# A change to a kernel

A Trainium2 kernel in Tile. Each change is traced through the code before it is run; then its result is given, and at the end why.

## The inputs

From the reference program:

~~~python
D_MODEL = 1024
BATCH = 1
SEQ = 512
DEPTH = 1
CHUNK = 64
N_MEM = 256
A_HEADS = 8
A_HEAD_DIM = 64
A_WIDTH = A_HEADS * A_HEAD_DIM
DECAY_LORA = 64
AAA_LORA = 64
GATE_LORA = 128
LNX_EPS = 64e-5
B_BLOCKS = 8
B_WIDTH = 512
B_BLOCK_DIM = B_WIDTH // B_BLOCKS
B_CONV = 4
LRU_C = 8.0
X_HEADS = 4
X_HEAD_DIM = D_MODEL // X_HEADS
D_FF = 2816
FFN_CONV = 3
NORM_EPS = 1e-6
RWKV_COLS = 3 * A_WIDTH + DECAY_LORA + AAA_LORA + GATE_LORA
P_IN = RWKV_COLS + 2 * B_WIDTH + 2 * D_MODEL
kernel_name = "hybrid_rwkv7_rglru_gated_block"
~~~

The reference program's inputs, by name, type and shape:

~~~text
x: float32 [1, 512, 1024]
mem: float32 [1, 256, 1024]
norm_mix_g: float32 [1, 1024]
w_in: float32 [1, 1024, 4864]
b_in: float32 [1, 4864]
mu_shift: float32 [1, 1792]
w0: float32 [1, 512]
w_lora_up: float32 [1, 64, 512]
a0: float32 [1, 512]
a_lora_up: float32 [1, 64, 512]
g_lora_up: float32 [1, 128, 512]
k_k: float32 [1, 512]
k_a: float32 [1, 512]
r_k: float32 [1, 8, 64]
lnx_g: float32 [1, 512]
lnx_b: float32 [1, 512]
w_branch_a: float32 [1, 512, 1024]
conv_b_w: float32 [1, 4, 512]
conv_b_b: float32 [1, 512]
w_rg_a: float32 [1, 8, 64, 64]
b_rg_a: float32 [1, 512]
w_rg_x: float32 [1, 8, 64, 64]
b_rg_x: float32 [1, 512]
lru_lambda: float32 [1, 512]
w_branch_b: float32 [1, 512, 1024]
w_mix_out: float32 [1, 1024, 1024]
norm_x_g: float32 [1, 1024]
norm_mem_g: float32 [1, 1024]
w_cq: float32 [1, 1024, 1024]
w_ckv: float32 [1, 1024, 2048]
w_co: float32 [1, 1024, 1024]
norm_ffn_g: float32 [1, 1024]
w_ffn_in: float32 [1, 1024, 5632]
ffn_conv_w: float32 [1, 3, 2816]
ffn_conv_b: float32 [1, 2816]
w_ffn_out: float32 [1, 2816, 1024]
norm_final_g: float32 [1024]
~~~

## The kernel

This version passes the check below. Parts that the changes do not touch are left out, as marked.

~~~python
import math
from contextlib import ExitStack
import concourse.bass as bass
import concourse.tile as tile
from concourse import mybir
from concourse._compat import with_exitstack
F32 = mybir.dt.float32
F32R = mybir.dt.float32r
AF = mybir.ActivationFunctionType
ALU = mybir.AluOpType
AX = mybir.AxisListType
PSUM = bass.MemoryType.PSUM
DRAM = bass.MemoryType.DRAM
P = 128
T = 512
D = 1024
KB = D // P
NMEM = 256
NH = 8
HD = 64
NC = T // HD
NPAIR = NH // 2
FB = 2816 // P
C0 = math.exp(-0.5)
IN_RWKV = [12, 13, 4, 5, 0, 1, 8, 9, 6, 7, 2, 3, 10, 11]
IN_REST = [22, 23, 24, 25, 26, 27, 28, 29, 30, 31, 32, 33, 34, 35, 36, 37, 14, 15, 16, 17, 18, 19, 20, 21]
NEARLY = 3
IN_ORDER = IN_RWKV + IN_REST
PV_LAYOUT = [
# ... lines 30 to 33 left out
PV = {}
# ... lines 35 to 38 left out
NPV = _o
NCONST = 2 * P + T + P
@with_exitstack
def hybrid_block_kernel(ctx: ExitStack, tc: tile.TileContext, xT_d, mT_d, pv_d, cst_d, win_d, wk_d, wv_d,
                        lup_d, gup_d, rga_d, rgx_d, wba_d, wbb_d, wmix_d, wq_d, wo_d, wfi_d, wfo_d, out_d):
    nc = tc.nc
    V, S, PE = nc.vector, nc.scalar, nc.tensor
    wp = ctx.enter_context(tc.tile_pool(name="wp", bufs=3))
    cp = ctx.enter_context(tc.tile_pool(name="cp", bufs=1))
    big = ctx.enter_context(tc.tile_pool(name="big", bufs=1))
    pmm = ctx.enter_context(tc.tile_pool(name="pmm", bufs=3, space=PSUM))
    prg_ctx = ExitStack()
    prg = prg_ctx.enter_context(tc.tile_pool(name="prg", bufs=1, space=PSUM))
    prw_ctx = ExitStack()
    prw = prw_ctx.enter_context(tc.tile_pool(name="prw", bufs=4, space=PSUM))
    dr = ctx.enter_context(tc.tile_pool(name="dr", bufs=1, space=DRAM))
    def mm_ps(name):
        return pmm.tile([P, T], F32, tag="mm", name=name)
    def rw_ps(name, pool=None, tag="rw", **kw):
        return (pool or prw).tile([P, T], F32, tag=tag, name=name, **kw)
    pv = cp.tile([P, NPV], F32, name="pv")
    cst = cp.tile([P, NCONST], F32, name="cst")
# ... lines 61 to 63 left out
    scmask = cst[:, 2 * P + T:]
    def par(name, i, n=1):
        o = PV[name][0]
        return pv[:, o + i:o + i + n]
    def parall(name):
        o, w = PV[name]
        return pv[:, o:o + w]
    wdma = []
    def stream(dram, name, between=None, order=None):
        for g in order or range(dram.shape[0]):
            with tc.high_priority():
                raw = wp.tile([P, 1024], F32, tag="wr", name=f"{name}_r{g}", bufs=4)
                n = 1024 if between is None else 512
                for o in range(0, 1024, n):
# ... lines 78 to 81 left out
                    elif len(wdma) == 1:
                        tc.add_manual_dep(ins.ins, wdma[0].ins.name, mybir.DependencyInfo(
                            mybir.DependencyClass.NoSync, mybir.DependencyReason.DATA), reason="order of the loads")
                between = None
                wdma.append(ins)
                hi = wp.tile([P, 1024], F32R, tag="wh", name=f"{name}_h{g}")
                lo = wp.tile([P, 1024], F32R, tag="wl", name=f"{name}_l{g}")
                for o in range(0, 1024, n):
                    S.copy(hi[:, o:o + n], raw[:, o:o + n])
                    V.tensor_tensor(lo[:, o:o + n], raw[:, o:o + n], hi[:, o:o + n].bitcast(F32), ALU.subtract)
            yield hi, lo
    def stream_quarters(srcs, name):
        for g in range(0, len(srcs), 2):
            with tc.high_priority():
                raw = wp.tile([P, 1024], F32, tag="wr", name=f"{name}_r{g // 2}", bufs=4)
                for i in range(2):
                    wdma.append(nc.sync.dma_start(raw[:, i * T:(i + 1) * T], srcs[g + i]))
                hi = wp.tile([P, 1024], F32R, tag="wh", name=f"{name}_h{g // 2}")
                lo = wp.tile([P, 1024], F32R, tag="wl", name=f"{name}_l{g // 2}")
                S.copy(hi, raw)
                V.tensor_tensor(lo, raw, hi.bitcast(F32), ALU.subtract)
            for i in range(2):
                sl = slice(i * T, (i + 1) * T)
                yield hi[:, sl], lo[:, sl]
    class Units:
        def __init__(self, dram, name, order=None):
            self.dram, self.name, self.it, self.left = dram, name, None, 0
            self.order = order
        def fill(self, between=None):
            if self.it is None:
                self.it = stream(self.dram, self.name, between, self.order)
            self.hi, self.lo = next(self.it)
            self.left, self.i = 8, 0
        def next(self):
            if self.left == 0:
                self.fill()
            i = self.i
            self.i += 1
            self.left -= 1
            return self.hi[:, i * P:(i + 1) * P], self.lo[:, i * P:(i + 1) * P]
    def sum_exact(ps, blocks, src, pool, tag, name, **kw):
        hi = pool.tile(list(src.shape), F32R, tag=tag, name=f"{name}_h", **kw)
        lo = pool.tile(list(src.shape), F32R, tag=tag, name=f"{name}_l", **kw)
        S.copy(hi, src)
        V.tensor_tensor(lo, src, hi.bitcast(F32), ALU.subtract)
        PE.matmul(ps, blocks, hi, start=True, stop=False)
        PE.matmul(ps, blocks, lo, start=False, stop=True)
    def mm3(ps, lh, ll, rh, rl, start, stop, **kw):
        PE.matmul(ps, lh, rh, start=start, stop=False, **kw)
        PE.matmul(ps, lh, rl, start=False, stop=False, **kw)
        PE.matmul(ps, ll, rh, start=False, stop=stop, **kw)
    def dense(ps, units, rhs, nkb):
        for kb in range(nkb):
            wh, wl = units.next()
            rh, rl = rhs(kb)
            mm3(ps, wh, wl, rh, rl, kb == 0, kb == nkb - 1)
    class Split:
        def __init__(self, name):
            self.t = [big.tile([P, KB, T], F32R, tag=f"act16_{i}", name=f"{name}_{i}") for i in range(2)]
        def __getitem__(self, key):
            return self.t[key[1]][(key[0],) + tuple(key[2:])]
    eps = cp.tile([P, 4], F32, name="eps")
    ones = cp.tile([P, P], F32, name="ones")
    V.memset(ones, 1.0)
    bonesr = cp.tile([P, P], F32R, name="bonesr")
# ... lines 147 to 150 left out
    def ln_exp_set():
        return tc.keep_in_program_order(S.preload_act_table_set("natural_log_exp_and_others"))
    def rsqrt(out, src, scale, bias, load=True):
        if load:
            ins = ln_exp_set()
            with tc.issue_after(ins.ins):
                S.activation(out, src, AF.Ln, scale=scale, bias=bias)
                S.activation(out, out, AF.Exp, scale=-0.5)
        else:
            S.activation(out, src, AF.Ln, scale=scale, bias=bias)
            S.activation(out, out, AF.Exp, scale=-0.5)
    class Tables:
        SETS = {AF.Ln: "natural_log_exp_and_others", AF.Exp: "natural_log_exp_and_others",
                AF.Sigmoid: "sigmoid_and_others", AF.Tanh: "sigmoid_and_others",
                AF.Gelu_apprx_tanh: "gelu_apprx_tanh_and_others"}
        def __init__(self):
            self.last = self.set = None
        def queue(self, f):
            if self.last is None:
                self.last = tc.keep_in_program_order(f())
            else:
                with tc.issue_after(self.last.ins):
                    self.last = f()
        def __call__(self, out, src, func, **kw):
            if self.SETS[func] != self.set:
                self.set = self.SETS[func]
                self.queue(lambda: S.preload_act_table_set(self.set))
            self.queue(lambda: S.activation(out, src, func, **kw))
        def rsqrt(self, out, src, scale, bias):
            self(out, src, AF.Ln, scale=scale, bias=bias)
            self(out, out, AF.Exp, scale=-0.5)
    def newton(y, v, t, scale, bias):
        V.tensor_scalar(t, v, scale, bias, ALU.mult, ALU.add)
        V.tensor_tensor(t, t, y, ALU.mult)
        V.tensor_tensor(t, t, y, ALU.mult)
        V.tensor_scalar(t, t, -0.5, 1.5, ALU.mult, ALU.add)
        V.tensor_tensor(y, y, t, ALU.mult)
    def rstd_bc(out, ssq, n, pool=None, scratch=None, load=True, **kw):
        ps = rw_ps("rs_ps", pool, **kw)
        PE.matmul(ps[:, :n], ones, ssq, start=True, stop=True)
        rsqrt(out, ps[:, :n], 1.0 / D, eps[:, 0:1], load)
        if scratch is not None:
            newton(out, ps[:, :n], scratch, 1.0 / D, 1e-6)
    dK = dr.tile([KB, P, NMEM], F32, name="dK")
    dV = dr.tile([2, P, D], F32, name="dV")
    h2 = Split("hT2")
    with tc.tile_pool(name="p0", bufs=1, reuse_waits="tile") as p0:
        ln_exp_set()
        mraw = p0.tile([P, KB, NMEM], F32, name="mraw")
        xraw = p0.tile([P, KB, T], F32, name="xraw")
        def load_m(q):
            with tc.high_priority():
                tc.keep_in_program_order(
                    nc.sync.dma_start(mraw[:, 2 * q:2 * q + 2, :], mT_d[:, 2 * q:2 * q + 2, :]))
# ... lines 205 to 208 left out
        m2 = p0.tile([P, 2, KB, NMEM], F32R, name="m2")
        mss = p0.tile([P, NMEM], F32, name="mss")
        msq = [p0.tile([P, NMEM], F32, tag="msq", name=f"msq{k}", bufs=2) for k in range(KB)]
# ... lines 212 to 220 left out
        rm = p0.tile([P, NMEM], F32, name="rm")
        rmt = p0.tile([P, NMEM], F32, name="rmt")
        rstd_bc(rm, mss, NMEM, scratch=rmt)
        rmc = p0.tile([P, 2], F32, name="rmc")
# ... lines 225 to 229 left out
        for m in range(KB):
# ... lines 231 to 235 left out
            kt = p0.tile([P, NMEM], F32, tag="kt", name=f"kt{m}", bufs=4)
            V.tensor_tensor(kt, ps[:, :NMEM], rm, ALU.mult)
            nc.gpsimd.dma_start(dK[m], kt)
        xss = p0.tile([P, T], F32, name="xss")
        for k in range(KB):
            if k == 0:
                S.activation(xss, xraw[:, k, :], AF.Square)
            else:
                xsq = p0.tile([P, T], F32, tag="xsq", name=f"xsq{k}", bufs=2)
                S.activation(xsq, xraw[:, k, :], AF.Square)
                V.tensor_tensor(xss, xss, xsq, ALU.add)
        def x_norm():
            rx = p0.tile([P, T], F32, name="rx")
            rstd_bc(rx, xss, T, prg, tag="rg")
            for k in range(KB):
                hf32 = p0.tile([P, T], F32, tag="hf32", name=f"hf32_{k}", bufs=2)
                V.scalar_tensor_tensor(hf32, xraw[:, k, :], par("nmix", k), rx, ALU.mult, ALU.mult)
                S.copy(h2[:, 0, k, :], hf32)
                V.tensor_tensor(h2[:, 1, k, :], hf32, h2[:, 0, k, :].bitcast(F32), ALU.subtract)
        st = stream(wv_d, "wv")
        for hf in range(2):
# ... lines 257 to 267 left out
            for i in range(2):
                vt = p0.tile([P, T], F32, tag="vt", name=f"vt{hf}_{i}", bufs=2)
# ... lines 270 to 273 left out
        dp = cp.tile([P, 80], F32, name="dp")
# ... lines 275 to 315 left out
    dG = dr.tile([16, P, T], F32, name="dG")
    dBo = dr.tile([4, P, T], F32, name="dBo")
    dM = dr.tile([NH * NC, HD, HD], F32, name="dM")
    dZ = dr.tile([2, NH * NC, 32, 32], F32, name="dZ")
    dZt = dr.tile([NH * NC, 32, 32], F32, name="dZt")
    def quarter(m, r, c):
        return wfi_d[2 * m + r - 1, :, (c - 1) * T:c * T]
    NQ = 2
    SLOT = {"s1": 0, "s2": 1, "s4": 2, "s3": 3}
    dS = [dr.tile([NQ, P, 4, T], F32, name=f"dS{b}") for b in range(FB // NQ)]
    def w_sums():
        for b in range(FB // NQ):
            def a(r, c):
                w = wfi_d[2 * NQ * b:2 * NQ * (b + 1)].rearrange("(n r) p f -> r p n f", r=2)
                return w[r - 1, :, :, (c - 1) * T:c * T]
            def s(name):
                return dS[b][:, :, SLOT[name], :].rearrange("n p f -> p n f")
            def put(out, src, **kw):
                tc.keep_in_program_order(nc.gpsimd.dma_start(out, src, **kw))
            put(s("s1"), a(2, 1))
            put(s("s3"), a(2, 1))
            put(s("s1"), a(2, 2), accum_op=ALU.add)
            put(s("s3"), a(1, 1), accum_op=ALU.add)
            put(s("s2"), s("s1"))
            put(s("s2"), a(1, 1), accum_op=ALU.add)
            put(s("s4"), s("s2"))
            put(s("s4"), a(1, 2), accum_op=ALU.add)
    pa_ctx = ExitStack()
    pa = pa_ctx.enter_context(tc.tile_pool(name="pa", bufs=1, reuse_waits="tile"))
    BZ = pa.tile([P, NPAIR * NC, P], F32, tag="AR", name="BZ")
    KBt = big.tile([P, NPAIR, 2 * NC + 1, HD], F32, tag="x16", name="KBt")
    vT = pa.tile([P, NPAIR, T], F32, name="vT")
    AK = pa.tile([P, 2, NPAIR * NC, P], F32, tag="SC", name="AK")
    PC = pa.tile([P, NPAIR, NC], F32, name="PC")
    tp_ctx = ExitStack()
    tp = tp_ctx.enter_context(tc.tile_pool(name="tp", bufs=1, reuse_waits="tile"))
    rg = tp.tile([P, 2, 4, P], F32, name="rg")
    nc.gpsimd.memset(rg, 0.0)
    w_sums()
    for i, dd in enumerate((rga_d, rgx_d)):
        for e in range(2):
            with tc.issue_after(wdma[-1].ins):
                nc.sync.dma_start(rg[e * HD:(e + 1) * HD, i, :, e * HD:(e + 1) * HD],
                                  dd.rearrange("(b e) i j -> e i b j", e=2)[e])
    sgx = tp.tile([P, T], F32, name="sgx")
    pp_ctx = ExitStack()
    pp = pp_ctx.enter_context(tc.tile_pool(name="pp", bufs=1, reuse_waits="tile"))
    lraw = [pp.tile([P, T], F32, tag="pk", name=f"lraw{i}", bufs=2) for i in range(2)]
    lhi = pp.tile([P, 2, T], F32R, name="lhi")
    llo = pp.tile([P, T], F32R, name="llo")
    half = (slice(0, HD), slice(HD, P))
    for i in range(2):
        with tc.issue_after(wdma[-1].ins):
            nc.sync.dma_start(lraw[i], lup_d[i])
    uin = Units(win_d, "win")
    def inproj(i):
        ps = mm_ps(f"in_ps{i}")
        dense(ps, uin, lambda kb: (h2[:, 0, kb, :], h2[:, 1, kb, :]), KB)
        return ps
    def evac_shift(ps, blk, out):
        q = pp.tile([P, T], F32, tag="q", name=f"q{blk}", bufs=2)
        V.tensor_copy(q[:, 0:1], qb[:, blk:blk + 1])
        S.activation(q[:, 1:T], ps[:, 0:T - 1], AF.Identity, scale=par("mu", blk), bias=par("b_in", blk))
        V.scalar_tensor_tensor(out, ps, omu[:, blk:blk + 1], q, ALU.mult, ALU.add)
    tab = Tables()
    twpa = pp.tile([P, T], F32, tag="pr", name="twpa", bufs=2)
    evac_shift(inproj(12), 12, twpa)
    tab(twpa[0:64, :], twpa[0:64, :], AF.Tanh)
    pwa = [pp.tile([P, T], F32R, name=f"pwa{i}") for i in range(2)]
# ... lines 385 to 393 left out
    def prep(j):
        sl = slice(j * P, (j + 1) * P)
        psw, psa = rw_ps(f"psw{j}"), rw_ps(f"psa{j}")
        for i, ps in enumerate((psw, psa)):
# ... lines 398 to 400 left out
        L = pp.tile([P, T], F32, tag="L", name=f"L{j}")
        tab(L, psw, AF.Sigmoid, bias=par("w0", j))
        at = pp.tile([P, T], F32, tag="at", name=f"at{j}")
        tab(at, psa, AF.Sigmoid, bias=par("a0", j))
        V.tensor_tensor_scan(L, smask, L, 0.0, ALU.mult, ALU.add)
        Pp = pp.tile([P, NC, HD + 1], F32, tag="Pp", name=f"Pp{j}")
        V.memset(Pp[:, :, 0:1], 1.0)
        tab(Pp[:, :, 1:], L.rearrange("p (c t) -> p c t", t=HD), AF.Exp, scale=-C0)
        tab(L, L, AF.Exp, scale=C0)
        V.tensor_copy(PC[:, j, :], Pp[:, :, HD])
        return at, L, Pp
    def prep2(j, pk, pr, at, Pi, Pp):
        c3 = lambda a: a.rearrange("p (c t) -> p c t", t=HD)
        kk = pp.tile([P, T], F32, tag="kk", name=f"kk{j}")
        S.activation(kk, pk, AF.Copy, scale=par("k_k", j))
        sq = pp.tile([P, T], F32, tag="q", name=f"sq{j}", bufs=2)
        S.activation(sq, kk, AF.Square)
        ps = rw_ps(f"ss{j}")
        PE.matmul(ps, bones, sq, start=True, stop=True)
# ... lines 420 to 427 left out
        S.activation(at, at, AF.Identity, scale=par("k_a", j), bias=oka[:, j:j + 1])
# ... lines 429 to 434 left out
    def bonus(j, pk, pr):
        V.scalar_tensor_tensor(pr, pr, par("r_k", j), pk, ALU.mult, ALU.mult)
        ps = rw_ps(f"bo{j}")
        PE.matmul(ps, bones, pr, start=True, stop=True)
        V.tensor_tensor(pr, ps, vT[:, j, :], ALU.mult)
        S.activation(pr, pr, AF.Identity, bias=par("lnx_b", j))
        nc.scalar.dma_start(dBo[j], pr)
    def kb_cols(j, e, c):
        return KBt[half[e], j, 2 * c + 1 - e:2 * c + 3 - e, :].rearrange("p a t -> p (a t)")
# ... lines 444 to 459 left out
    def gate_block(b):
        ps = inproj(22 + b)
        sg = tp.tile([P, T], F32, tag="st", name=f"gs{b}", bufs=2)
        tab(sg, ps, AF.Sigmoid, bias=par("b_in", 22 + b))
        nc.scalar.dma_start(dG[b], sg)
    for jp in range(2):
        js = (2 * jp, 2 * jp + 1)
        pks, prs = {}, {}
        for j in js:
            pks[j] = pp.tile([P, T], F32, tag="pk", name=f"pk{j}", bufs=2)
            evac_shift(inproj(4 + j), 4 + j, pks[j])
        for j in js:
            prs[j] = pp.tile([P, T], F32, tag="pr", name=f"pr{j}", bufs=2)
# ... lines 473 to 485 left out
    pq = pq_ctx.enter_context(tc.tile_pool(name="pq", bufs=1, reuse_waits="tile"))
    YB = pq.tile([P, 4, T], F32, name="YB")
    with tc.tile_pool(name="pz", bufs=1, reuse_waits="tile") as pz:
        Nm = pz.tile([P, 32, 32], F32, name="Nm")
        Zt = pz.tile([P, 32, 32], F32, name="Zt")
        Zn = pz.tile([P, 32, 32], F32, name="Zn")
        zz = pz.tile([P, 31 * 31], F32, name="zz")
# ... lines 493 to 508 left out
    pz = pz_ctx.enter_context(tc.tile_pool(name="pza", bufs=1, reuse_waits="tile"))
    ZA = pz.tile([P, 2, 32, 32], F32, name="ZA")
# ... lines 511 to 517 left out
    for g in range(4):
# ... lines 519 to 525 left out
        Hs = pz.tile([P, 16, 32], F32, tag="Hs", name=f"Hs{g}", bufs=2)
# ... lines 527 to 541 left out
    pch = pch_ctx.enter_context(tc.tile_pool(name="pch", bufs=1, space=PSUM, reuse_waits="tile"))
    ch_ctx = ExitStack()
    ch = ch_ctx.enter_context(tc.tile_pool(name="ch", bufs=1, reuse_waits="tile"))
    gup = ch.tile([P, T], F32, name="gup")
# ... lines 546 to 549 left out
    def ch_ps(name, tag):
        return pch.tile([P, T], F32, tag=tag, name=name)
    def rows_v(c):
        UV = ch.tile([P, 2, NPAIR, HD], F32, tag="UV", name=f"UV{c}", bufs=2)
        ps = ch_ps(f"vr{c}", "kv")
# ... lines 555 to 563 left out
        vm = ch.tile([P, NPAIR], F32, tag="vm", name=f"vm{c}", bufs=2)
# ... lines 565 to 570 left out
    def rows_kb(c):
        KBr = ch.tile([P, 2, NPAIR, HD], F32, tag="KBr", name=f"KBr{c}", bufs=2)
        for e in range(2):
            ps = ch_ps(f"kbr{c}_{e}", ("kv", "s")[e])
            for j in range(NPAIR):
                PE.transpose(ps[:, j * HD:(j + 1) * HD], kb_cols(j, e, c), ident[half[e], half[e]])
            S.copy(KBr[:, e], j3(ps[:, 0:256]))
        return KBr
    def pc_b(c):
        return PC[:, :, c].unsqueeze(2).to_broadcast([P, NPAIR, HD])
    def chunk(c, UV, KBr, SP):
# ... lines 582 to 588 left out
        Xs = ch.tile([P, NPAIR, HD], F32, tag="Xs", name=f"Xs{c}", bufs=2)
# ... lines 590 to 615 left out
        if not last:
            nKB = rows_kb(c + 1)
            Sn = ch.tile([P, NPAIR, HD], F32, tag="Sn", name=f"Sn{c}", bufs=2)
# ... lines 619 to 625 left out
        if c < NC - 2:
            SP = ch.tile([P, NPAIR, HD], F32, tag="SP", name=f"SP{c}", bufs=2)
# ... lines 628 to 638 left out
    ya2 = pa.tile([P, 2, 4, T], F32R, tag="AR", name="ya2")
    def group_norm(hf, jp, ps, psg):
        n = T // 2
        ts = slice(hf * n, (hf + 1) * n)
        js = slice(2 * jp, 2 * jp + 2)
        nm = f"{hf}_{jp}"
        bo = ch.tile([P, 2, n], F32, tag="bo", name=f"bo{nm}", bufs=2)
        nc.scalar.dma_start(bo, dBo[js, :, ts].rearrange("j p t -> p j t"))
        y2 = ch.tile([P, 2, n], F32, tag="y2", name=f"y2{nm}", bufs=2)
# ... lines 648 to 659 left out
        V.tensor_tensor(yT[:, js, ts], y2, g3, ALU.mult)
    def split_ya(hf, jp):
        ts = slice(hf * 256, (hf + 1) * 256)
        js = slice(2 * jp, 2 * jp + 2)
        S.copy(ya2[:, 0, js, ts], yT[:, js, ts])
        V.tensor_tensor(ya2[:, 1, js, ts], yT[:, js, ts], ya2[:, 0, js, ts].bitcast(F32), ALU.subtract)
    def px_gates(b):
        ps = inproj(14 + b)
        xb = tp.tile([P, T], F32, tag="xb", name=f"xb{b}", bufs=2)
        S.activation(xb, ps, AF.Identity, scale=par("cbw", 12 + b), bias=cbias[:, b:b + 1])
# ... lines 670 to 677 left out
        ga = tp.tile([P, T], F32, tag="ga", name=f"ga{b}", bufs=2)
        gx = tp.tile([P, T], F32, tag="gx", name=f"gx{b}", bufs=2)
        tab(ga, psa, AF.Sigmoid, bias=par("b_ga", b))
        tab(gx, psx, AF.Sigmoid, bias=par("b_gx", b))
        V.tensor_tensor(xb, xb, gx, ALU.mult)
        tab(gx, ga, AF.Tanh, scale=c4[:, b:b + 1])
        return b, xb, ga, gx
    def px_scan(b, xb, ga, gx):
        tab(ga, ga, AF.Exp, scale=c8[:, b:b + 1])
        tab(gx, gx, AF.Ln, bias=eps[:, 2:3])
        tab(gx, gx, AF.Exp, scale=0.5)
        V.scalar_tensor_tensor(gx, ga, 1.0, gx, ALU.add, ALU.mult)
        V.memset(gx[:, 0:1], 1.0)
        V.tensor_tensor(xb, xb, gx, ALU.mult)
        V.tensor_tensor_scan(YB[:, b, :], ga, xb, 0.0, ALU.mult, ALU.add)
    def py_block(b):
        ps = inproj(18 + b)
        ge = tp.tile([P, T], F32, tag="st", name=f"ge{b}", bufs=2)
        with tc.high_priority():
            tab(ge, ps, AF.Gelu_apprx_tanh, bias=par("b_in", 18 + b))
            V.tensor_tensor(YB[:, b, :], YB[:, b, :], ge, ALU.mult)
# ... lines 699 to 720 left out
    yb2 = big.tile([P, 2, 4, T], F32R, tag="act16_0", name="yb2")
    mB = big.tile([P, KB, T], F32, tag="act16_1", name="mB")
# ... lines 723 to 728 left out
    for m in range(KB):
        gb = tp.tile([P, T], F32, tag="st", name=f"gb{m}", bufs=2)
# ... lines 731 to 736 left out
    mg2 = pa.tile([P, 2, KB, T], F32R, tag="SC", name="mg2")
    pm_ctx = ExitStack()
    pm = pm_ctx.enter_context(tc.tile_pool(name="pm", bufs=2, reuse_waits="tile"))
    ua = Units(wba_d, "wba")
    for m in range(KB):
        ga = pm.tile([P, T], F32, tag="ga", name=f"gta{m}")
# ... lines 743 to 749 left out
    xr = big.tile([P, KB, T], F32, tag="x16", name="xr")
    hx = Split("hx")
    ssx = cp.tile([P, T], F32, tag="ssq", name="ssx")
    def residual(ps, m, prev, ssq, hout, gname, pool, first):
        V.tensor_tensor(xr[:, m, :], ps, prev, ALU.add)
        g = par(gname, m)
        S.activation(hout[:, 0, m, :], xr[:, m, :], AF.Identity, scale=g)
        V.scalar_tensor_tensor(hout[:, 1, m, :], xr[:, m, :], g, hout[:, 0, m, :].bitcast(F32),
                               ALU.mult, ALU.subtract)
        if first:
            S.activation(ssq, xr[:, m, :], AF.Square)
        else:
            sq = pool.tile([P, T], F32, tag="rsq", name=f"rsq_{gname}{m}", bufs=2)
            S.activation(sq, xr[:, m, :], AF.Square)
            V.tensor_tensor(ssq, ssq, sq, ALU.add)
    um = Units(wmix_d, "wmix")
    for m in range(KB):
        xin = pm.tile([P, T], F32, tag="xin", name=f"xin{m}")
        nc.scalar.dma_start(xin, xT_d[:, m, :])
        ps = mm_ps(f"mix_ps{m}")
        dense(ps, um, lambda kb: (mg2[:, 0, kb, :], mg2[:, 1, kb, :]), KB)
        residual(ps, m, xin, ssx, hx, "nx", pm, m == 0)
    pm_ctx.close()
    pa_ctx.close()
    prg_ctx.close()
    pb_ctx = ExitStack()
    pb = pb_ctx.enter_context(tc.tile_pool(name="pb", bufs=1, reuse_waits="tile"))
    rxc = pb.tile([P, 4], F32, name="rxc")
    nrx = pb.tile([P, 4], F32, name="nrx")
    pat_ctx = ExitStack()
    pat = pat_ctx.enter_context(tc.tile_pool(name="pat", bufs=1, space=PSUM, reuse_waits="tile"))
    psc = rw_ps("rxc_ps", pat, "sc", bufs=2)
    for i in range(4):
        PE.matmul(psc[:, i:i + 1], ssx[:, i * P:(i + 1) * P], ones[:, 0:1], start=True, stop=True)
# ... lines 784 to 787 left out
    o2 = pb.tile([P, 2, KB, T], F32R, name="o2")
    pk_ctx = ExitStack()
    pk = pk_ctx.enter_context(tc.tile_pool(name="pk", bufs=1, reuse_waits="tile"))
    K2 = pk.tile([P, 2, KB, NMEM], F32R, name="K2")
    V2 = pk.tile([P, 2, 2, D], F32R, name="V2")
    for i in range(2):
        kv = pk.tile([P, 4, NMEM], F32, tag="kv", name=f"kvk{i}")
        ks = slice(4 * i, 4 * i + 4)
        nc.scalar.dma_start(kv, dK[ks].rearrange("m p n -> p m n"))
        S.copy(K2[:, 0, ks], kv)
        V.tensor_tensor(K2[:, 1, ks], kv, K2[:, 0, ks].bitcast(F32), ALU.subtract)
    for i in range(2):
        kv = pk.tile([P, D], F32, tag="kv", name=f"kvv{i}")
        nc.scalar.dma_start(kv, dV[i])
        S.copy(V2[:, 0, i], kv)
        V.tensor_tensor(V2[:, 1, i], kv, V2[:, 0, i].bitcast(F32), ALU.subtract)
    uq = Units(wq_d, "wq")
    def q_head(hd):
        q2 = pk.tile([P, 2, 2, T], F32R, tag="q2", name=f"q2_{hd}", bufs=2)
        for i in range(2):
            ps = mm_ps(f"q_ps{hd}_{i}")
            dense(ps, uq, lambda kb: (hx[:, 0, kb, :], hx[:, 1, kb, :]), KB)
            S.copy(q2[:, 0, i, :], ps)
            V.tensor_tensor(q2[:, 1, i, :], ps, q2[:, 0, i, :].bitcast(F32), ALU.subtract)
        return q2
    def attend(hd, q2):
        prT = pk.tile([P, 2, 2, T], F32R, tag="prT", name=f"prT{hd}", bufs=2)
        prps = [rw_ps(f"prT_ps{hd}_{i}", pat, "prT", bufs=2) for i in range(2)]
        for tt in range(4):
            sl = slice(tt * P, (tt + 1) * P)
            ps = rw_ps(f"sc_ps{hd}_{tt}", pat, "sc", bufs=2)
            for i in range(2):
                kb = 2 * hd + i
                PE.matmul(ps[:, :NMEM], q2[:, 0, i, sl], K2[:, 0, kb, :], start=(i == 0), stop=False)
                PE.matmul(ps[:, :NMEM], q2[:, 0, i, sl], K2[:, 1, kb, :], start=False, stop=False)
                PE.matmul(ps[:, :NMEM], q2[:, 1, i, sl], K2[:, 0, kb, :], start=False, stop=(i == 1))
            st = pk.tile([P, 4], F32, tag="smst", name=f"smst{hd}_{tt}", bufs=4)
            V.tensor_reduce(st[:, 0:1], ps[:, :NMEM], AX.X, ALU.max)
            V.tensor_tensor(st[:, 1:2], st[:, 0:1], nrx[:, tt:tt + 1], ALU.mult)
            ex = pk.tile([P, NMEM], F32, tag="ex", name=f"ex{hd}_{tt}", bufs=3)
# ... lines 828 to 850 left out
    H = T // 2
    pr = ctx.enter_context(tc.tile_pool(name="pr", bufs=1, side="right", reuse_waits="tile"))
    hq = [big.tile([P, 2, 2, 4, H], F32R, tag=f"act16_{i}", name=f"hq{i}") for i in range(2)]
    hop = [hq[0][:, 0], hq[0][:, 1], hq[1][:, 0], hq[1][:, 1]]
    hop += [pr.tile([P, 2, 4, H], F32R, tag=f"hr{i}", name=f"hr{i}") for i in range(3)]
    hop = dict(zip(("B11", "b1", "b2", "B22", "b3", "B21", "b4"), hop))
    ssf = cp.tile([P, T], F32, tag="ssq", name="ssf")
    def split_op(names, src, i):
        for k, n in enumerate(names):
            sl = slice(k * H, (k + 1) * H)
            S.copy(hop[n][:, 0, i, :], src[:, sl])
            V.tensor_tensor(hop[n][:, 1, i, :], src[:, sl], hop[n][:, 0, i, :].bitcast(F32), ALU.subtract)
    ph_ctx = ExitStack()
    ph = ph_ctx.enter_context(tc.tile_pool(name="ph", bufs=2, reuse_waits="tile"))
    order = [0, 4, 1, 5, 2, 6, 3, 7]
    uo = Units(wo_d, "wo", order)
    for m in order:
        ps = mm_ps(f"co_ps{m}")
        dense(ps, uo, lambda kb: (o2[:, 0, kb, :], o2[:, 1, kb, :]), KB)
        V.tensor_tensor(xr[:, m, :], ps, xr[:, m, :], ALU.add)
        h = ph.tile([P, T], F32, tag=f"h{m // 4}", name=f"h{m}")
        S.activation(h, xr[:, m, :], AF.Identity, scale=par("nffn", m))
        i = m % 4
        if m < 4:
            h1 = h
            split_op(("B11",), h, i)
            b1 = ph.tile([P, H], F32, tag="b1", name=f"b1_{i}")
            V.tensor_tensor(b1, h[:, 0:H], h[:, H:T], ALU.subtract)
            split_op(("b1",), b1, i)
        else:
            bs = ph.tile([P, 3 * H], F32, tag="bs", name=f"bs{i}")
# ... lines 882 to 885 left out
            split_op(("b2",), b2, i)
            split_op(("B21", "B22"), h, i)
            split_op(("b3", "b4"), bs[:, H:], i)
        if m == 0:
            S.activation(ssf, xr[:, m, :], AF.Square)
        else:
            sq = ph.tile([P, T], F32, tag="rsq", name=f"rsq_nffn{m}")
            S.activation(sq, xr[:, m, :], AF.Square)
            V.tensor_tensor(ssf, ssf, sq, ALU.add)
    ph_ctx.close()
    pb_ctx.close()
    pat_ctx.close()
    pc = ctx.enter_context(tc.tile_pool(name="pc", bufs=2, reuse_waits="tile"))
    pf = ctx.enter_context(tc.tile_pool(name="pf", bufs=1, space=PSUM, reuse_waits="tile"))
    rf = pc.tile([P, T], F32, name="rf", bufs=1)
    first, rest = ("A11", "s1"), ("s2", "s4", "s3", "A12", "A22")
    plan = [(0, first), (1, first), (0, rest), (1, rest)]
    for m in range(2, FB):
        plan += [(m, first), (m, rest)]
    def source(m, n):
        if n[0] == "A":
            return quarter(m, int(n[1]), int(n[2]))
        return dS[m // NQ][m % NQ, :, SLOT[n], :]
    wq = stream_quarters([source(m, n) for m, ns in plan for n in ns], "wfi")
    RHS = {"A11": "B11", "s1": "b1", "s2": "b2", "s4": "B22", "s3": "b3", "A12": "B21", "A22": "b4"}
    def product(n, out, start):
        wh, wl = next(wq)
        b = hop[RHS[n]]
        for i in range(4):
            sl = slice(i * P, (i + 1) * P)
            mm3(out, wh[:, sl], wl[:, sl], b[:, 0, i, :], b[:, 1, i, :], start and i == 0, i == 3, skip_group_check=not start)
    NEARLY_G = FB - 14
    g2, graw, st = [], {}, {}
    for m, ns in plan:
        if ns is first:
            X, YZ = mm_ps(f"fx_ps{m}"), rw_ps(f"fyz_ps{m}", pf, "fu", bufs=3)
            sn = pc.tile([P, T], F32, tag="sn", name=f"sn{m}")
            p5 = pc.tile([P, H], F32, tag="p5", name=f"p5_{m}")
            st[m] = X, YZ, sn, p5
            X = X[:, 0:H]
            product("A11", X, True)
            S.copy(sn[:, 0:H], X)
            product("s1", YZ[:, H:T], True)
            S.copy(p5, YZ[:, H:T])
            if m == 1:
                rstd_bc(rf, ssf, T, pf)
            continue
        X, YZ, sn, p5 = st.pop(m)
        X = X[:, 0:H]
        product("s2", X, False)
        S.copy(sn[:, H:T], X)
        product("s4", YZ[:, H:T], False)
        product("s3", X, False)
        V.tensor_tensor(p5, X, p5, ALU.add)
        product("A12", YZ[:, 0:H], True)
        product("A22", X, False)
        s = pc.tile([P, T], F32, tag="s", name=f"fs{m}")
        V.tensor_tensor(s, YZ, sn, ALU.add)
        V.tensor_tensor(s, s, rf, ALU.mult)
        ac = pc.tile([P, T], F32, tag="ac", name=f"fa{m}")
        S.activation(ac, s, AF.Identity, scale=par("fcw", 44 + m), bias=par("fcb", m))
        for k in range(1, 3):
            V.scalar_tensor_tensor(ac[:, k:], s[:, 0:T - k], par("fcw", 22 * (2 - k) + m), ac[:, k:],
                                   ALU.mult, ALU.add)
        S.activation(ac, ac, AF.Gelu_apprx_tanh)
        if m < NEARLY_G:
            out = s
        else:
            out = graw[m] = pc.tile([P, T], F32, name=f"graw{m}", bufs=1)
        V.scalar_tensor_tensor(out[:, 0:H], X, -1.0, ac[:, 0:H], ALU.mult, ALU.mult)
        V.scalar_tensor_tensor(out[:, H:T], p5, -1.0, ac[:, H:T], ALU.mult, ALU.mult)
        if m < NEARLY_G:
            g = pc.tile([P, 2, T], F32R, name=f"g2_{m}", bufs=1)
            S.copy(g[:, 0, :], out)
            V.tensor_tensor(g[:, 1, :], out, g[:, 0, :].bitcast(F32), ALU.subtract)
            g2.append(g)
    gl = [big.tile([P, 4, 2, T], F32R, tag=f"act16_{i}", name=f"gl{i}") for i in range(2)]
    late = [t[:, k] for t in gl for k in range(4)]
    for i in range(3):
        t = pr.tile([P, 2, 2, T], F32R, tag=f"hr{i}", name=f"gr{i}")
        late += [t[:, 0], t[:, 1]]
    for m in range(NEARLY_G, FB):
        g = late[m - NEARLY_G]
        S.copy(g[:, 0, :], graw[m])
        V.tensor_tensor(g[:, 1, :], graw[m], g[:, 0, :].bitcast(F32), ALU.subtract)
        g2.append(g)
    uf = Units(wfo_d, "wfo")
    ln_exp_set()
    sso = cp.tile([P, T], F32, tag="ssq", name="sso")
    ro = pc.tile([P, T], F32, name="ro", bufs=1)
    def ffn_out(ps, m, ts, pts):
        n = ts.stop - ts.start
        t1 = pc.tile([P, T], F32, tag="s", name=f"t1_{m}_{ts.start}")
        V.tensor_tensor(t1[:, :n], ps[:, pts], rf[:, ts], ALU.mult)
        V.tensor_tensor(xr[:, m, ts], t1[:, :n], xr[:, m, ts], ALU.add)
        sq = sso if m == 0 else pc.tile([P, T], F32, tag="ac", name=f"t2_{m}_{ts.start}")
        S.activation(sq[:, :n], xr[:, m, ts], AF.Square)
        S.activation(xr[:, m, ts], xr[:, m, ts], AF.Identity, scale=par("nfin", m))
        if 0 < m < KB - 1:
            V.tensor_tensor(sso[:, ts], sso[:, ts], sq[:, :n], ALU.add)
        return sq[:, :n]
    for m in range(KB - 1):
        ps = mm_ps(f"fo_ps{m}")
        dense(ps, uf, lambda kb: (g2[kb][:, 0, :], g2[kb][:, 1, :]), FB)
        ffn_out(ps, m, slice(0, T), slice(0, T))
    last = [uf.next() for _ in range(FB)]
    for hf in range(2):
        ts = slice(hf * 256, (hf + 1) * 256)
        ps = mm_ps(f"fol_ps{hf}")
        for kb in range(FB):
            mm3(ps[:, :256], last[kb][0], last[kb][1], g2[kb][:, 0, ts], g2[kb][:, 1, ts], kb == 0, kb == FB - 1)
        step = 128 if hf else 256
        for o in range(0, 256, step):
            ts = slice(hf * 256 + o, hf * 256 + o + step)
            sq = ffn_out(ps, KB - 1, ts, slice(o, o + step))
            pss = rw_ps(f"rs_ps{ts.start}", pf, "fu", bufs=3)
            PE.matmul(pss[:, :step], ones, sso[:, ts], start=True, stop=False)
            PE.matmul(pss[:, :step], ones, sq, start=False, stop=True)
            rsqrt(ro[:, ts], pss[:, :step], 1.0 / D, eps[:, 0:1], load=False)
            nb = 4 if hf else 2
            for m in range(0, KB, nb):
                ms = slice(m, m + nb)
                V.tensor_tensor(xr[:, ms, ts], xr[:, ms, ts],
                                ro[:, ts].unsqueeze(1).to_broadcast([P, nb, step]), ALU.mult)
                nc.sync.dma_start(out_d[:, ms, ts], xr[:, ms, ts])
def _lay(inputs):
    import numpy as np
    I = {k: np.asarray(v) for k, v in inputs.items()}
    f = np.float32
    def cols(w, kdim, order=None):
        k, m = w.shape
        u = w.reshape(k // P, P, m // P, P).transpose(2, 0, 1, 3)
        if order is not None:
            u = u[order]
        u = u.reshape(-1, 8, P, P).transpose(0, 2, 1, 3)
        return np.ascontiguousarray(u.reshape(-1, P, 1024))
    def vec(a):
        return a.reshape(-1, P).T
# ... lines 1024 to 1047 left out
    return [
# ... lines 1049 to 1053 left out
        ("lup", c(np.stack([np.tile(I[k][0], (2, 1)) for k in ("w_lora_up", "a_lora_up")]))),
# ... lines 1055 to 1060 left out
def kernel(**inputs):
# ... lines 1062 to 1066 left out
    for name, a in _lay(inputs):
        arrays[f"in_{name}"] = a
        args.append(nc.dram_tensor(f"in_{name}", a.shape, mybir.dt.from_np(a.dtype), kind="ExternalInput").ap())
    args.append(nc.dram_tensor("out", (P, KB, T), F32, kind="ExternalOutput").ap())
# ... lines 1071 to 1076 left out
~~~

## The check

Each version is built for the chip and then run in the instruction-level simulator with its race detector on. The run must end, and the outputs must be finite and agree with the reference within bounds. A version can fail by a data race, a semaphore race, a deadlock, NaN or inf, wrong values, a read of memory that it has not written, or a refusal by the build. The simulator fills memory that was never written with NaN and refuses most reads of bytes that still belong to an earlier tile. Tile gives a tile its slot at its first write; tiles of one tag take their slots in the order in which the code first writes them, while other ready work may be reordered; a deadlock over slots is found when the kernel is built. The race detector takes semaphore waits and drains, with what follows from them, as order. Queue order serves between TensorE's matmuls and transposes, except in the row-tile case below; on another engine it does not order a compute instruction's write after an earlier compute instruction's read, whatever the distance. It also counts as data races, when nothing orders them, two engines on one PSUM bank and 32-partition quadrant, reads included; two matmuls from different row tiles of one tiling mode into one bank and quadrant; and two Pool instructions in which different Q7 cores both read or both write the same 16 partitions, the cores being counted from each operand's start partition. A wait on an engine's compute instruction covers its earlier compute instructions. Most reads of SBUF or PSUM bytes last written under another tensor's name are refused, padding included.

## Change 1, to the kernel above

~~~diff
--- before.py
+++ after.py
@@ -46,7 +46,8 @@
     wp = ctx.enter_context(tc.tile_pool(name="wp", bufs=3))
     cp = ctx.enter_context(tc.tile_pool(name="cp", bufs=1))
     big = ctx.enter_context(tc.tile_pool(name="big", bufs=1))
-    pmm = ctx.enter_context(tc.tile_pool(name="pmm", bufs=3, space=PSUM))
+    pmm_ctx = ExitStack()
+    pmm = pmm_ctx.enter_context(tc.tile_pool(name="pmm", bufs=3, space=PSUM))
     prg_ctx = ExitStack()
     prg = prg_ctx.enter_context(tc.tile_pool(name="prg", bufs=1, space=PSUM))
     prw_ctx = ExitStack()
@@ -91,18 +92,16 @@
                     V.tensor_tensor(lo[:, o:o + n], raw[:, o:o + n], hi[:, o:o + n].bitcast(F32), ALU.subtract)
             yield hi, lo
     def stream_quarters(srcs, name):
-        for g in range(0, len(srcs), 2):
+        for g, src in enumerate(srcs):
             with tc.high_priority():
-                raw = wp.tile([P, 1024], F32, tag="wr", name=f"{name}_r{g // 2}", bufs=4)
-                for i in range(2):
-                    wdma.append(nc.sync.dma_start(raw[:, i * T:(i + 1) * T], srcs[g + i]))
-                hi = wp.tile([P, 1024], F32R, tag="wh", name=f"{name}_h{g // 2}")
-                lo = wp.tile([P, 1024], F32R, tag="wl", name=f"{name}_l{g // 2}")
+                raw = wp.tile([P, 2, T], F32, tag="wr", name=f"{name}_r{g}", bufs=4)
+                wdma.append(nc.sync.dma_start(raw, src))
+                hi = wp.tile([P, 2, T], F32R, tag="wh", name=f"{name}_h{g}")
+                lo = wp.tile([P, 2, T], F32R, tag="wl", name=f"{name}_l{g}")
                 S.copy(hi, raw)
                 V.tensor_tensor(lo, raw, hi.bitcast(F32), ALU.subtract)
             for i in range(2):
-                sl = slice(i * T, (i + 1) * T)
-                yield hi[:, sl], lo[:, sl]
+                yield hi[:, i], lo[:, i]
     class Units:
         def __init__(self, dram, name, order=None):
             self.dram, self.name, self.it, self.left = dram, name, None, 0
@@ -127,14 +126,22 @@
         PE.matmul(ps, blocks, hi, start=True, stop=False)
         PE.matmul(ps, blocks, lo, start=False, stop=True)
     def mm3(ps, lh, ll, rh, rl, start, stop, **kw):
-        PE.matmul(ps, lh, rh, start=start, stop=False, **kw)
+        first = PE.matmul(ps, lh, rh, start=start, stop=False, **kw)
         PE.matmul(ps, lh, rl, start=False, stop=False, **kw)
         PE.matmul(ps, ll, rh, start=False, stop=stop, **kw)
-    def dense(ps, units, rhs, nkb):
+        return first
+    sums = iter(())
+    def sum_behind(ins, n=1):
+        for put in (p for p, _ in zip(sums, range(n))):
+            tc.add_manual_dep(tc.keep_in_program_order(put()).ins, ins.ins.name, mybir.DependencyInfo(
+                mybir.DependencyClass.Sync, mybir.DependencyReason.DATA), reason="pace of the sums")
+    def dense(ps, units, rhs, nkb, nsum=0):
         for kb in range(nkb):
             wh, wl = units.next()
             rh, rl = rhs(kb)
-            mm3(ps, wh, wl, rh, rl, kb == 0, kb == nkb - 1)
+            ins = mm3(ps, wh, wl, rh, rl, kb == 0, kb == nkb - 1)
+            if nsum and kb % (nkb // nsum) == 0:
+                sum_behind(ins)
     class Split:
         def __init__(self, name):
             self.t = [big.tile([P, KB, T], F32R, tag=f"act16_{i}", name=f"{name}_{i}") for i in range(2)]
@@ -318,28 +325,32 @@
     dM = dr.tile([NH * NC, HD, HD], F32, name="dM")
     dZ = dr.tile([2, NH * NC, 32, 32], F32, name="dZ")
     dZt = dr.tile([NH * NC, 32, 32], F32, name="dZt")
-    def quarter(m, r, c):
-        return wfi_d[2 * m + r - 1, :, (c - 1) * T:c * T]
+    def quarter(m, r, c, n):
+        w = wfi_d[2 * m:2 * (m + n)].rearrange("(n r) p f -> r p n f", r=2)
+        return w[r - 1, :, :, (c - 1) * T:c * T]
     NQ = 2
     SLOT = {"s1": 0, "s2": 1, "s4": 2, "s3": 3}
     dS = [dr.tile([NQ, P, 4, T], F32, name=f"dS{b}") for b in range(FB // NQ)]
     def w_sums():
-        for b in range(FB // NQ):
-            def a(r, c):
-                w = wfi_d[2 * NQ * b:2 * NQ * (b + 1)].rearrange("(n r) p f -> r p n f", r=2)
-                return w[r - 1, :, :, (c - 1) * T:c * T]
+        def put(b, out, src, acc=True):
             def s(name):
                 return dS[b][:, :, SLOT[name], :].rearrange("n p f -> p n f")
-            def put(out, src, **kw):
-                tc.keep_in_program_order(nc.gpsimd.dma_start(out, src, **kw))
-            put(s("s1"), a(2, 1))
-            put(s("s3"), a(2, 1))
-            put(s("s1"), a(2, 2), accum_op=ALU.add)
-            put(s("s3"), a(1, 1), accum_op=ALU.add)
-            put(s("s2"), s("s1"))
-            put(s("s2"), a(1, 1), accum_op=ALU.add)
-            put(s("s4"), s("s2"))
-            put(s("s4"), a(1, 2), accum_op=ALU.add)
+            if type(src) is tuple:
+                src = quarter(b * NQ, *src, n=NQ)
+            else:
+                src = s(src)
+            kw = dict(accum_op=ALU.add) if acc else {}
+            return lambda: nc.gpsimd.dma_start(s(out), src, **kw)
+        nb = FB // NQ
+        for b in range(nb + 1):
+            for k in range(4):
+                if b < nb:
+                    yield (put(b, "s1", (2, 1), False), put(b, "s1", (2, 2)),
+                           put(b, "s3", (2, 1), False), put(b, "s3", (1, 1)))[k]
+                if b and k < 2:
+                    yield (put(b - 1, "s4", "s2", False), put(b - 1, "s4", (1, 2)))[k]
+                elif b < nb and k > 1:
+                    yield (put(b, "s2", "s1", False), put(b, "s2", (1, 1)))[k - 2]
     pa_ctx = ExitStack()
     pa = pa_ctx.enter_context(tc.tile_pool(name="pa", bufs=1, reuse_waits="tile"))
     BZ = pa.tile([P, NPAIR * NC, P], F32, tag="AR", name="BZ")
@@ -351,7 +362,7 @@
     tp = tp_ctx.enter_context(tc.tile_pool(name="tp", bufs=1, reuse_waits="tile"))
     rg = tp.tile([P, 2, 4, P], F32, name="rg")
     nc.gpsimd.memset(rg, 0.0)
-    w_sums()
+    sums = w_sums()
     for i, dd in enumerate((rga_d, rgx_d)):
         for e in range(2):
             with tc.issue_after(wdma[-1].ins):
@@ -368,9 +379,9 @@
         with tc.issue_after(wdma[-1].ins):
             nc.sync.dma_start(lraw[i], lup_d[i])
     uin = Units(win_d, "win")
-    def inproj(i):
+    def inproj(i, nsum=1):
         ps = mm_ps(f"in_ps{i}")
-        dense(ps, uin, lambda kb: (h2[:, 0, kb, :], h2[:, 1, kb, :]), KB)
+        dense(ps, uin, lambda kb: (h2[:, 0, kb, :], h2[:, 1, kb, :]), KB, nsum)
         return ps
     def evac_shift(ps, blk, out):
         q = pp.tile([P, T], F32, tag="q", name=f"q{blk}", bufs=2)
@@ -767,7 +778,7 @@
         xin = pm.tile([P, T], F32, tag="xin", name=f"xin{m}")
         nc.scalar.dma_start(xin, xT_d[:, m, :])
         ps = mm_ps(f"mix_ps{m}")
-        dense(ps, um, lambda kb: (mg2[:, 0, kb, :], mg2[:, 1, kb, :]), KB)
+        dense(ps, um, lambda kb: (mg2[:, 0, kb, :], mg2[:, 1, kb, :]), KB, 1)
         residual(ps, m, xin, ssx, hx, "nx", pm, m == 0)
     pm_ctx.close()
     pa_ctx.close()
@@ -806,7 +817,7 @@
         q2 = pk.tile([P, 2, 2, T], F32R, tag="q2", name=f"q2_{hd}", bufs=2)
         for i in range(2):
             ps = mm_ps(f"q_ps{hd}_{i}")
-            dense(ps, uq, lambda kb: (hx[:, 0, kb, :], hx[:, 1, kb, :]), KB)
+            dense(ps, uq, lambda kb: (hx[:, 0, kb, :], hx[:, 1, kb, :]), KB, 2)
             S.copy(q2[:, 0, i, :], ps)
             V.tensor_tensor(q2[:, 1, i, :], ps, q2[:, 0, i, :].bitcast(F32), ALU.subtract)
         return q2
@@ -866,7 +877,7 @@
     uo = Units(wo_d, "wo", order)
     for m in order:
         ps = mm_ps(f"co_ps{m}")
-        dense(ps, uo, lambda kb: (o2[:, 0, kb, :], o2[:, 1, kb, :]), KB)
+        dense(ps, uo, lambda kb: (o2[:, 0, kb, :], o2[:, 1, kb, :]), KB, 1)
         V.tensor_tensor(xr[:, m, :], ps, xr[:, m, :], ALU.add)
         h = ph.tile([P, T], F32, tag=f"h{m // 4}", name=f"h{m}")
         S.activation(h, xr[:, m, :], AF.Identity, scale=par("nffn", m))
@@ -895,70 +906,74 @@
     ph_ctx.close()
     pb_ctx.close()
     pat_ctx.close()
+    pmm_ctx.close()
     pc = ctx.enter_context(tc.tile_pool(name="pc", bufs=2, reuse_waits="tile"))
     pf = ctx.enter_context(tc.tile_pool(name="pf", bufs=1, space=PSUM, reuse_waits="tile"))
     rf = pc.tile([P, T], F32, name="rf", bufs=1)
-    first, rest = ("A11", "s1"), ("s2", "s4", "s3", "A12", "A22")
-    plan = [(0, first), (1, first), (0, rest), (1, rest)]
-    for m in range(2, FB):
-        plan += [(m, first), (m, rest)]
+    RHS = {"A11": "B11", "s1": "b1", "s2": "b2", "s4": "B22", "s3": "b3", "A12": "B21", "A22": "b4"}
     def source(m, n):
         if n[0] == "A":
-            return quarter(m, int(n[1]), int(n[2]))
-        return dS[m // NQ][m % NQ, :, SLOT[n], :]
-    wq = stream_quarters([source(m, n) for m, ns in plan for n in ns], "wfi")
-    RHS = {"A11": "B11", "s1": "b1", "s2": "b2", "s4": "B22", "s3": "b3", "A12": "B21", "A22": "b4"}
+            return quarter(m, int(n[1]), int(n[2]), NQ)
+        return dS[m // NQ][:, :, SLOT[n], :].rearrange("n p f -> p n f")
+    wq = stream_quarters([source(m, n) for m in range(0, FB, NQ) for n in RHS], "wfi")
     def product(n, out, start):
         wh, wl = next(wq)
         b = hop[RHS[n]]
         for i in range(4):
             sl = slice(i * P, (i + 1) * P)
-            mm3(out, wh[:, sl], wl[:, sl], b[:, 0, i, :], b[:, 1, i, :], start and i == 0, i == 3, skip_group_check=not start)
+            ins = mm3(out, wh[:, sl], wl[:, sl], b[:, 0, i, :], b[:, 1, i, :], start and i == 0, i == 3,
+                      skip_group_check=not start)
+            if n in ("A11", "s4") and i == 0:
+                sum_behind(ins)
     NEARLY_G = FB - 14
-    g2, graw, st = [], {}, {}
-    for m, ns in plan:
-        if ns is first:
-            X, YZ = mm_ps(f"fx_ps{m}"), rw_ps(f"fyz_ps{m}", pf, "fu", bufs=3)
-            sn = pc.tile([P, T], F32, tag="sn", name=f"sn{m}")
-            p5 = pc.tile([P, H], F32, tag="p5", name=f"p5_{m}")
-            st[m] = X, YZ, sn, p5
-            X = X[:, 0:H]
-            product("A11", X, True)
-            S.copy(sn[:, 0:H], X)
-            product("s1", YZ[:, H:T], True)
-            S.copy(p5, YZ[:, H:T])
-            if m == 1:
-                rstd_bc(rf, ssf, T, pf)
-            continue
-        X, YZ, sn, p5 = st.pop(m)
-        X = X[:, 0:H]
-        product("s2", X, False)
-        S.copy(sn[:, H:T], X)
-        product("s4", YZ[:, H:T], False)
-        product("s3", X, False)
-        V.tensor_tensor(p5, X, p5, ALU.add)
-        product("A12", YZ[:, 0:H], True)
-        product("A22", X, False)
-        s = pc.tile([P, T], F32, tag="s", name=f"fs{m}")
-        V.tensor_tensor(s, YZ, sn, ALU.add)
-        V.tensor_tensor(s, s, rf, ALU.mult)
-        ac = pc.tile([P, T], F32, tag="ac", name=f"fa{m}")
-        S.activation(ac, s, AF.Identity, scale=par("fcw", 44 + m), bias=par("fcb", m))
-        for k in range(1, 3):
-            V.scalar_tensor_tensor(ac[:, k:], s[:, 0:T - k], par("fcw", 22 * (2 - k) + m), ac[:, k:],
-                                   ALU.mult, ALU.add)
-        S.activation(ac, ac, AF.Gelu_apprx_tanh)
-        if m < NEARLY_G:
-            out = s
-        else:
-            out = graw[m] = pc.tile([P, T], F32, name=f"graw{m}", bufs=1)
-        V.scalar_tensor_tensor(out[:, 0:H], X, -1.0, ac[:, 0:H], ALU.mult, ALU.mult)
-        V.scalar_tensor_tensor(out[:, H:T], p5, -1.0, ac[:, H:T], ALU.mult, ALU.mult)
-        if m < NEARLY_G:
-            g = pc.tile([P, 2, T], F32R, name=f"g2_{m}", bufs=1)
-            S.copy(g[:, 0, :], out)
-            V.tensor_tensor(g[:, 1, :], out, g[:, 0, :].bitcast(F32), ALU.subtract)
-            g2.append(g)
+    g2, graw = [], {}
+    for m0 in range(0, FB, NQ):
+        ms = range(m0, m0 + NQ)
+        X = {m: pf.tile([P, T], F32, tag="x", name=f"fx_ps{m}", bufs=4)[:, 0:H] for m in ms}
+        YZ = {m: pf.tile([P, T], F32, tag="yz", name=f"fyz_ps{m}", bufs=4) for m in ms}
+        sn = {m: pc.tile([P, T], F32, tag="sn", name=f"sn{m}", bufs=3) for m in ms}
+        p5 = {m: pc.tile([P, H], F32, tag="p5", name=f"p5_{m}", bufs=3) for m in ms}
+        for m in ms:
+            product("A11", X[m], True)
+            S.copy(sn[m][:, 0:H], X[m])
+        for m in ms:
+            product("s1", YZ[m][:, H:T], True)
+            S.copy(p5[m], YZ[m][:, H:T])
+        if m0 == 0:
+            rstd_bc(rf, ssf, T, pf, tag="yz", bufs=4)
+        for m in ms:
+            product("s2", X[m], False)
+            S.copy(sn[m][:, H:T], X[m])
+        for m in ms:
+            product("s4", YZ[m][:, H:T], False)
+        for m in ms:
+            product("s3", X[m], False)
+            V.tensor_tensor(p5[m], X[m], p5[m], ALU.add)
+        for m in ms:
+            product("A12", YZ[m][:, 0:H], True)
+        for m in ms:
+            product("A22", X[m], False)
+        for m in ms:
+            s = pc.tile([P, T], F32, tag="s", name=f"fs{m}")
+            V.tensor_tensor(s, YZ[m], sn[m], ALU.add)
+            V.tensor_tensor(s, s, rf, ALU.mult)
+            ac = pc.tile([P, T], F32, tag="ac", name=f"fa{m}")
+            S.activation(ac, s, AF.Identity, scale=par("fcw", 44 + m), bias=par("fcb", m))
+            for k in range(1, 3):
+                V.scalar_tensor_tensor(ac[:, k:], s[:, 0:T - k], par("fcw", 22 * (2 - k) + m), ac[:, k:],
+                                       ALU.mult, ALU.add)
+            S.activation(ac, ac, AF.Gelu_apprx_tanh)
+            if m < NEARLY_G:
+                out = s
+            else:
+                out = graw[m] = pc.tile([P, T], F32, name=f"graw{m}", bufs=1)
+            V.scalar_tensor_tensor(out[:, 0:H], X[m], -1.0, ac[:, 0:H], ALU.mult, ALU.mult)
+            V.scalar_tensor_tensor(out[:, H:T], p5[m], -1.0, ac[:, H:T], ALU.mult, ALU.mult)
+            if m < NEARLY_G:
+                g = pc.tile([P, 2, T], F32R, name=f"g2_{m}", bufs=1)
+                S.copy(g[:, 0, :], out)
+                V.tensor_tensor(g[:, 1, :], out, g[:, 0, :].bitcast(F32), ALU.subtract)
+                g2.append(g)
     gl = [big.tile([P, 4, 2, T], F32R, tag=f"act16_{i}", name=f"gl{i}") for i in range(2)]
     late = [t[:, k] for t in gl for k in range(4)]
     for i in range(3):
@@ -985,20 +1000,20 @@
             V.tensor_tensor(sso[:, ts], sso[:, ts], sq[:, :n], ALU.add)
         return sq[:, :n]
     for m in range(KB - 1):
-        ps = mm_ps(f"fo_ps{m}")
+        ps = pf.tile([P, T], F32, tag="x", name=f"fo_ps{m}", bufs=4)
         dense(ps, uf, lambda kb: (g2[kb][:, 0, :], g2[kb][:, 1, :]), FB)
         ffn_out(ps, m, slice(0, T), slice(0, T))
     last = [uf.next() for _ in range(FB)]
     for hf in range(2):
         ts = slice(hf * 256, (hf + 1) * 256)
-        ps = mm_ps(f"fol_ps{hf}")
+        ps = pf.tile([P, T], F32, tag="x", name=f"fol_ps{hf}", bufs=4)
         for kb in range(FB):
             mm3(ps[:, :256], last[kb][0], last[kb][1], g2[kb][:, 0, ts], g2[kb][:, 1, ts], kb == 0, kb == FB - 1)
         step = 128 if hf else 256
         for o in range(0, 256, step):
             ts = slice(hf * 256 + o, hf * 256 + o + step)
             sq = ffn_out(ps, KB - 1, ts, slice(o, o + step))
-            pss = rw_ps(f"rs_ps{ts.start}", pf, "fu", bufs=3)
+            pss = rw_ps(f"rs_ps{ts.start}", pf, "yz", bufs=4)
             PE.matmul(pss[:, :step], ones, sso[:, ts], start=True, stop=False)
             PE.matmul(pss[:, :step], ones, sq, start=False, stop=True)
             rsqrt(ro[:, ts], pss[:, :step], 1.0 / D, eps[:, 0:1], load=False)
~~~

### Trace

1. Hunks in order.
 - `pmm` moves to its own `pmm_ctx` (3 PSUM banks).
 - `stream_quarters`: one `[P, 2, T]` load per source, tags `wr`/`wh`/`wl`, yielding `hi[:, i], lo[:, i]`.
 - `mm3` returns its first matmul; new `sums` and `sum_behind`; `dense` gains `nsum`.
 - `quarter` spans `n` blocks; `w_sums` becomes a generator of closures that issue DMAs on `dS[b]`.
 - `sums = w_sums()` replaces the call that issued all 88 DMAs.
 - `inproj`, mix, q and co calls pass `nsum` of 1, 1, 2 and 1.
 - FFN loop: pairs of blocks, tags `x` and `yz` (4 banks each), `sn`/`p5` with 3 buffers, and `sum_behind` in `product`.
 - Output loop: `fo_ps`, `fol_ps` on `x`; `rs_ps` on `yz`.

2. PSUM. At the FFN, `pat_ctx.close()` and then `pmm_ctx.close()` run before `pf` first writes. `prg_ctx.close()` is printed; the close of `prw_ctx` is not. `x` takes 4 banks and `yz` 4, together the 8 banks of a partition. Each `[P, T]` F32 tile is 2 KiB, one bank. Does the bank total overflow? With all the earlier pools closed it is exactly 8; `prw` and `pch` must already be gone for `pat` (5 banks) to stand beside `pmm` (3), since `prw` alone has 4. It closes.

3. Accumulation in `X` and `YZ`. `A11` starts `X`; `s2`, `s3`, `A22` add with `start=False`, and copies or adds read the partial sum between. `YZ[:, H:T]` is started by `s1` and continued by `s4`; then `A12` starts `YZ[:, 0:H]`. By the Trainium skill's page on PSUM, that start clears the bits of the whole bank but not its data. Is the right half added to afterwards? No: its last product is `s4`, issued before `A12`. The values in `H:T` stay. For m0 = 0 the tiles are blocks 0 and 1; a middle trip is m0 = 10; the last is m0 = 20 with 20 and 21. The `rs_ps` tile is a third `yz` tile and ends with `rstd_bc`. Closed.

4. Weight sources. `quarter(m0, r, c, 2)` takes rows 2·m0 to 2·m0+3 and gives `[P, 2, T]`; for m0 = 20 rows 40 to 43 of 44. `raw` is `[P, 2, T]`, still 4 KiB. The list order is `for n in RHS`: A11, s1, s2, s4, s3, A12, A22. The loop calls `product` in that order, each name twice. 11 × 7 = 77 loads serve 154 products. Consistent.

5. SBUF. `sn` grows by one 2 KiB buffer and `p5` by one 1 KiB buffer. Growth is small and the total cannot be formed from the printed lines.

6. Who writes `dS`. The generator yields, for b = 0, six items: index 0 `s1` copy, 1 `s1` add, 2 `s3` copy, 3 `s2` copy from `s1`, 4 `s3` add, 5 `s2` add. For each b = 1 to 10 it yields eight: `s1` copy, `s4` copy of b-1, `s1` add, `s4` add of b-1, `s3` copy, `s2` copy, `s3` add, `s2` add. For b = 11: `s4` copy and `s4` add of block 10. Total 6 + 80 + 2 = 88, the same as the old 11 × 8. As a sequence it is complete and ordered.

7. Who draws it. Calls of `sum_behind`: 38 from `inproj`, 8 mix, 16 q (8 tiles with `nsum` 2), 8 co; 70 before the FFN, then 4 per pair. At one item per call, 70 + 4·5 = 90 covers all 88. Would each sum precede its reader? Item 70 reaches all of b = 8's `s1`, `s2`, `s3`, ahead of m0 = 0. At that pace the design holds together.

8. Does one call draw one item? The line is `for put in (p for p, _ in zip(sums, range(n)))` with n = 1. `zip` asks its arguments left to right. First round: `next(sums)` gives item 0, `range(1)` gives 0, and the pair is yielded. The `for` loop then asks again: `next(sums)` gives item 1, then `range(1)` is exhausted and `zip` stops. Item 1 has left the generator and is never called. `sums` is one persistent generator, found through the closure, so the next call begins at item 2. Each call issues one DMA and discards one.

9. By hand. Calls 1, 2, 3 issue items 0, 2, 4: `s1` copy, `s3` copy, `s3` add of block 0. Discarded: `s1` add, `s2` copy, `s2` add. Block 1 begins at item 6, even; its kept items are 6 `s1` copy, 8 `s1` add, 10 `s3` copy, 12 `s3` add. Discarded are 7 and 9 (`s4` of block 0) and 11 and 13 (`s2` of block 1). Eight per block keeps the parity, so the same holds for a middle block 5 and for block 10, which begins at 78. The tail: item 86, `s4` copy of block 10, is kept; 87, its add, is discarded. The 44 issued calls end at mix tile m = 5 (38 + 6).

10. Consequence. Slot `s2` of every `dS[b]` has no writer, and slot `s4` none for blocks 0 to 9. `dS[b]` does have writes to `s1` and `s3`, and a read of another part of it is not a read of an unallocated tile. Call 44 issues `put(10, "s4", "s2", False)`: `nc.gpsimd.dma_start` with source `dS[10][:, :, 1, :]`, bytes nothing wrote. After it, `stream_quarters` loads `s2` of block 0 for `product("s2", X[m], False)`, and then `s4`, equally unwritten. Could any other line fill those slots? The only printed writers of `dS` are the closures of `w_sums`. Block 0's `s1` also lacks its (2, 2) quarter, a finite error in itself.

11. Could another fault come before? The manual dependence goes from the new DMA to an earlier matmul, the argument order of the printed `tc.add_manual_dep(ins.ins, wdma[0].ins.name, ...)` in `stream`; the matmul `ins` is traced before `put()` and does not need that DMA, so no cycle forms. `keep_in_program_order` is kept for the Pool queue. The surviving accumulates follow the copy into the same slot, which Tile tracks as an overlap and waits on. No earlier race is seen.

12. Finding. The loss is in Python and happens on every schedule. The first read of unwritten DRAM is the block-10 copy of `s2`, or, if loads run early, the FFN load of `s2`. The unwritten memory holds NaN, so the same fault could be reported as NaN when `S.copy(hi, raw)` meets it; block 0's wrong `s1` would rank last. The direct description is a read of memory never written.

Verdict before the run: it reads memory that it has not written, or goes out of bounds (chance of passing: 3 in 100).

### Result

The version produced NaN or inf.

~~~text
NonfiniteError: dS10_720 has 131072 nan elements, 100%
~~~

## Trying a fix

Steps 8 to 10 found this. The 131072 NaN elements of `dS10_720` are 2·128·512, one slot of `dS[10]`: the `s4` copy of call 44, read from the unwritten `s2`. A repair must draw exactly `n` closures, so `range(n)` has to be asked before `sums`.

~~~diff
--- before.py
+++ after.py
@@ -133,5 +133,5 @@
     sums = iter(())
     def sum_behind(ins, n=1):
-        for put in (p for p, _ in zip(sums, range(n))):
+        for put in (p for _, p in zip(range(n), sums)):
             tc.add_manual_dep(tc.keep_in_program_order(put()).ins, ins.ins.name, mybir.DependencyInfo(
                 mybir.DependencyClass.Sync, mybir.DependencyReason.DATA), reason="pace of the sums")
~~~

With `range(n)` first, `zip` stops before it draws a second closure, so no item is lost. 70 items are issued before the FFN, covering `s1`, `s2`, `s3` of blocks 0 to 8 and `s4` of 0 to 7; five pairs issue the other 18, ahead of the readers of blocks 8, 9 and 10. The new risk is twice as many paced DMAs, whose waits could show an ordering fault that the loss hid. The dependences all point backwards, so that is unlikely. Chance of passing: 88 in 100.

The patched version passed the check.

The run confirms that drawing from `range(n)` first removes the NaN, and that the paced sums build and run without a race or deadlock; the patched version was not run on a chip. The patch cures the fault, adds no order beyond the change's own pacing and gives up none of the change. Asking `range(n)` first is one way to draw exactly n closures, not the only one: `itertools.islice(sums, n)` would do so too. The forecast's 70 items before the FFN rest partly on left-out `inproj` calls. The printed lines show no other place to mend.

## Why change 1 failed

The deciding rule is Python's, visible in the code: `zip` asks its arguments from left to right and does not give back what it has drawn when a later one is exhausted. Before the change nothing was drawn: `w_sums` ran to its end in one call and issued every DMA itself.

A chip would be harmed too (not run): the missing DMAs are absent from the program, so the FFN would load whatever those slots of DRAM held.

The trace in hindsight. The verdict before the run missed the reported class, though its cause was right. Step 8 decided it: "Item 1 has left the generator and is never called."

Step 12 named the reported class as an alternative, but "The direct description is a read of memory never written" was not what the run gave: it reported NaN. It also placed the report of NaN at `S.copy(hi, raw)` in the FFN, while the message names `dS10_720`, the tile of the block-10 copy, which comes earlier.

The recounts hold: 88 items, 44 issued DMAs, tail 86 kept and 87 dropped. The count of 38 `inproj` calls rests partly on left-out lines, and so do the 70 calls before the FFN and mix tile m = 5.

The second error, block 0's `s1` lacking its (2, 2) quarter, has the same origin and is absent from the patched version, which issues every item.

To carry over. When a change paces work by drawing n items at a time from a shared generator, check how many each draw consumes: `zip` with the generator first takes one extra item if one is left, while `zip` with `range(n)` first takes no more than n.
